# A change to a kernel

A Trainium2 kernel in raw Bass. Each change is traced through the code before it is run; then its result is given, and at the end why.

## The inputs

From the reference program:

~~~python
D_MODEL = 1024
BATCH = 1
SEQ = 1024
DEPTH = 1
CHUNK = 64
HEAD_DIM = 64
NORM_EPS = 1e-6
SB_HEADS = 4
SB_BLOCK = 128
SWA_HEADS = 4
SWA_KV_HEADS = 2
SWA_GROUP = SWA_HEADS // SWA_KV_HEADS
SWA_WINDOW = 128
SWA_WINDOW_CHUNKS = SWA_WINDOW // CHUNK
GLA_HEADS = 4
GLA_DK = 64
GLA_DV = 128
GLA_GATE_RANK = 16
GLA_GATE_TAU = 16.0
SB_W = SB_HEADS * HEAD_DIM
SWA_QW = SWA_HEADS * HEAD_DIM
SWA_KVW = SWA_KV_HEADS * HEAD_DIM
GLA_KW = GLA_HEADS * GLA_DK
GLA_VW = GLA_HEADS * GLA_DV
MIX_W = SB_W + SWA_QW + GLA_VW
IN_SPLITS = (SB_W, SB_W, SB_W, SWA_QW, SWA_KVW, SWA_KVW, GLA_KW, GLA_KW, GLA_VW, GLA_VW, GLA_GATE_RANK)
IN_W = sum(IN_SPLITS)
PEER_HEADS = 8
PEER_KEYS = 128
PEER_EXPERTS = PEER_KEYS * PEER_KEYS
PEER_DQ = 256
PEER_TOPK = 16
PEER_TOKEN_BLOCK = 128
kernel_name = "hybrid_sb_swa_gla_peer_trunk"
F32 = jnp.float32
_drawn_inputs = setup_inputs
def setup_inputs(seed: int = 0) -> dict:
    key = jax.random.key(seed)
    ks = jax.random.split(key, 20)
    n = jax.random.normal
    L, D = DEPTH, D_MODEL
    return {
        "x": n(ks[0], (BATCH, SEQ, D), F32),
        "c": n(ks[1], (BATCH, D), F32),
        "w_ada": n(ks[2], (L, D, 6 * D), F32) * (0.3 * D ** -0.5),
        "b_ada": n(ks[3], (L, 6 * D), F32) * 0.01,
        "g_norm_mix": 1.0 + 0.02 * n(ks[4], (L, D), F32),
        "w_in": n(ks[5], (L, D, IN_W), F32) * D ** -0.5,
        "g_q": 1.0 + 0.02 * n(ks[6], (L, HEAD_DIM), F32),
        "g_k": 1.0 + 0.02 * n(ks[7], (L, HEAD_DIM), F32),
        "sinks": 0.5 * n(ks[8], (L, SWA_HEADS), F32),
        "w_gla_a": n(ks[9], (L, GLA_GATE_RANK, GLA_KW), F32) * GLA_GATE_RANK ** -0.5,
        "b_gla_a": 0.01 * n(ks[10], (L, GLA_KW), F32),
        "g_mix_out": 1.0 + 0.02 * n(ks[11], (L, MIX_W), F32),
        "w_out": n(ks[12], (L, MIX_W, D), F32) * MIX_W ** -0.5,
        "g_norm_ffn": 1.0 + 0.02 * n(ks[13], (L, D), F32),
        "w_peer_q": n(ks[14], (L, D, PEER_HEADS * PEER_DQ), F32) * D ** -0.5,
        "peer_keys": n(ks[15], (L, 2, PEER_KEYS, PEER_DQ // 2), F32) * (PEER_DQ // 2) ** -0.5,
        "peer_u": n(ks[16], (L, PEER_EXPERTS, D), F32) * D ** -0.5,
        "peer_v": n(ks[17], (L, PEER_EXPERTS, D), F32),
    }
def setup_inputs(seed=0):
    import zlib
    import numpy as np
    out = dict(_drawn_inputs(seed))
    spreads = {}
    factors = {'b_ada': 3.414,
     'g_norm_mix': 6.988,
     'g_q': 8.0,
     'g_k': 8.0,
     'sinks': 8.0,
     'w_gla_a': 3.623,
     'b_gla_a': 64.0,
     'g_mix_out': 21.594,
     'g_norm_ffn': 26.198}
    for name, (base, spread) in spreads.items():
        noise = np.random.default_rng([zlib.crc32(name.encode()), seed]).standard_normal(out[name].shape)
        drawn = base * np.exp(spread * noise) if base else spread * noise
        out[name] = __import__('jax').numpy.asarray(drawn.astype(out[name].dtype))
    for name, factor in factors.items():
        out[name] = (out[name] * factor).astype(out[name].dtype)
    return out
~~~

## The kernel

This version passes the check below. Parts that the changes do not touch are left out, as marked.

~~~python
from contextlib import ExitStack
import numpy as np
import concourse.bass as bass
from concourse import mybir
F32 = mybir.dt.float32
F32R = mybir.dt.float32r
BF16 = mybir.dt.bfloat16
U32 = mybir.dt.uint32
ALU = mybir.AluOpType
ACT = mybir.ActivationFunctionType
AX = mybir.AxisListType
LINE = 512
P = 128
T = 1024
NT = T // P
D = 1024
KD = D // P
HALF = 512
EPS = 1e-6
HD = 64
H = 4
DV = 128
CHUNK = 64
# ... lines 24 to 28 left out
TOPK = 16
NEG = -1.0e30
SOFT_LINEAR = 30.0
NFM = 8
TMW = 256
NTM = 7
TM_SBV, TM_SWQ, TM_SWK, TM_SWV, TM_GV, TM_GG = 0, 256, 512, 640, 768, 1280
# ... lines 36 to 42 left out
class Steps:
    def __init__(self, eng, sem):
        self.eng, self.sem, self.n = eng, sem, 0
    def link(self, ins):
        self.n += 1
        ins.then_inc(self.sem, 1)
        self.eng.wait_ge(self.sem, self.n)
TAKEN = []
# ... lines 51 to 59 left out
def allocators(nc, ctx):
    def sb(name, shape, dt=F32):
        return ctx.enter_context(nc.sbuf_tensor(name, shape, dt, align_bytes=LINE if dt is F32R else 32))
    def ps(name, shape, dt=F32):
        return ctx.enter_context(nc.psum_tensor(name, shape, dt))
    def sem(name):
        TAKEN.append(nc.alloc_semaphore(name))
        return TAKEN[-1]
    return sb, ps, sem
class Norm:
    def __init__(self, nc, ctx, k, src, which, hi, lo, tag):
        sb, ps, sem = allocators(nc, ctx)
        self.nc, self.k, self.src, self.which, self.hi, self.lo = nc, k, src, which, hi, lo
# ... lines 73 to 154 left out
def adaln_and_norm(nc, k, d, constants, hi, lo):
    with ExitStack() as ctx:
        sb, ps, sem = allocators(nc, ctx)
# ... lines 158 to 174 left out
        with nc.Block() as block:
            @block.sync
            def _(sp):
                def load_half(i):
                    m, h = halves[i]
                    src = d["w_ada"][:, m * D + h * HALF:m * D + (h + 1) * HALF].rearrange("(k p) n -> p k n", p=P)
# ... lines 181 to 220 left out
            def _(dve):
# ... lines 222 to 229 left out
                def take(i):
                    m, h = halves[i]
                    js = slice(h * HJ, (h + 1) * HJ)
                    dve.wait_ge(row_ready, i + 1)
                    nc.vector.tensor_tensor(masked[:], row[:, i].rearrange("p (j c) -> p j c", j=HJ),
                                            k.ident[:].unsqueeze(1).to_broadcast([P, HJ, P]),
                                            ALU.mult).then_inc(row_taken, 1)
                    dve.wait_ge(row_taken, i + 1)
                    s.link(nc.vector.tensor_reduce(column[:], masked[:], AX.X, ALU.add))
                    if m == 0:
                        s.link(nc.vector.tensor_tensor(k.shift[:, 0, js], column[:], b_col[:, m, js], ALU.add))
                    else:
                        s.link(nc.vector.tensor_tensor(column[:], column[:], b_col[:, m, js], ALU.add))
                        s.link(nc.vector.scalar_tensor_tensor(k.scale[:, 0, js], column[:], 1.0,
                                                              g_col[:, 0, js], ALU.add, ALU.mult))
# ... lines 245 to 253 left out
def project_in(nc, k, d, hi, lo, fm, tm, wide_row):
    with ExitStack() as ctx:
        sb, ps, sem = allocators(nc, ctx)
# ... lines 257 to 265 left out
        part = [wide_row[:, b * HALF:(b + 1) * HALF] for b in range(2)]
# ... lines 267 to 269 left out
        pre, soft, cum = ([spare(at), spare(at + P)] for at in (TM_GV, TM_GV + 2 * P, TM_GG))
# ... lines 271 to 287 left out
        PAIRS = NTM // 2
# ... lines 289 to 302 left out
        def evacuate_act(n):
            kind, j, wide = jobs[n]
            if kind == "fm":
                nc.scalar.wait_ge(done, n + 1)
                nc.scalar.activation(fm[:, j], out[:, n % 2, 0:T], ACT.Copy).then_inc(evacuated, 1)
            elif kind == "lr":
                nc.scalar.wait_ge(done, n + 1)
                nc.scalar.activation(lr, tiles(out[0:RANK, n % 2, 0:T]), ACT.Copy).then_inc(evacuated, 1)
        def evacuate_dve(n):
            kind, j, wide = jobs[n]
            if kind == "pair" and j % 2:
                if j == 1:
                    nc.vector.wait_ge(evacuated, ACT_JOBS)
                for i, t in enumerate(turns):
                    if i < NT - 1:
                        nc.vector.wait_ge(tile_done, (NT - 1) * (j // 2) + i + 1)
                    else:
                        nc.vector.wait_ge(done, n + 1)
                    nc.vector.tensor_copy(tm[:, t, j // 2 * HALF:(j // 2 + 1) * HALF], bank(t)).then_inc(evacuated, 1)
            elif kind == "tm":
                nc.vector.wait_ge(done, n + 1)
                nc.vector.tensor_copy(tm[:, :, j * TMW:(j + 1) * TMW],
                                      out[:, 1].rearrange("p (t c) -> p t c", t=NT)).then_inc(evacuated, 1)
        with nc.Block(no_gpsimd_drain=True) as block:
            @block.sync
            def _(sp):
                def load_late(i):
                    m, h = late[i]
                    for kk in range(KD):
# ... lines 332 to 334 left out
                        src = d["w_ada"][kk * P:(kk + 1) * P, m * D + h * HALF:m * D + (h + 1) * HALF]
                        sp.dma_start(ada[n % BUFS], src).then_inc(ada_in[n % BUFS], 16)
                for n, (kind, j, wide) in enumerate(jobs):
# ... lines 338 to 345 left out
                    if n == 1:
                        for dst, name in ((wa, "w_gla_a"), (ba, "b_gla_col"), (fresh, "chunk_fresh")):
                            src = d[name][:, 0:P] if dst is fresh else d[name]
                            sp.dma_start(dst, src).then_inc(gate_in, 16)
# ... lines 350 to 352 left out
            def _(act):
                def logs(g):
                    act.wait_ge(capped, g + 1)
                    s.link(nc.scalar.activation(soft[g], soft[g], ACT.Exp))
                    nc.scalar.activation(soft[g], soft[g], ACT.Ln, bias=1.0).then_inc(soft_ready, 1)
                def exponentials(g):
                    act.wait_ge(cum_ready, g + 1)
                    nc.scalar.activation(soft[g], cum[g], ACT.Exp, scale=1.0 / TAU).then_inc(e_ready, 1)
                    nc.scalar.activation(pre[g], cum[g], ACT.Exp, scale=-1.0 / TAU).then_inc(e_ready, 1)
# ... lines 362 to 366 left out
                for n, (kind, j, wide) in enumerate(jobs):
                    act.wait_ge(w_arrived[n % 2], 16 * (n // 2 + 1))
                    if n >= 2:
                        act.wait_ge(done, n - 1)
# ... lines 371 to 382 left out
            def _(dve):
                s = Steps(dve, vec)
                def accumulate(i):
                    if i >= 2:
                        dve.wait_ge(row_ready, i - 1)
                    for kk in range(KD):
# ... lines 389 to 393 left out
                        else:
                            dve.wait_ge(ada_used, n)
                            last = nc.vector.scalar_tensor_tensor(part[i % 2], ada[n % BUFS], c, part[i % 2],
                                                                  ALU.mult, ALU.add)
                        last.then_inc(ada_used, 1)
                def take(i):
                    m, h = late[i]
                    which, js, at = m // 3, slice(h * HJ, (h + 1) * HJ), slice(h * HALF, (h + 1) * HALF)
                    row = out[:, (i + 1) % 2, 3 * HALF:4 * HALF]
                    dve.wait_ge(row_ready, i + 1)
                    if m in (2, 5):
                        gate = (k.gate1, k.gate2)[which][:, at]
                        nc.vector.tensor_tensor(gate, gate, row, ALU.subtract).then_inc(row_taken, 1)
                    elif m == 3:
                        nc.vector.tensor_tensor(k.shift[:, which, js], k.b_col[:, m, js], row[:, 0:HJ],
                                                ALU.subtract).then_inc(row_taken, 1)
                    else:
                        s.link(nc.vector.tensor_tensor(column[:], k.b_col[:, m, js], row[:, 0:HJ], ALU.subtract))
                        nc.vector.scalar_tensor_tensor(k.scale[:, which, js], column[:], 1.0, k.g_col[:, which, js],
                                                       ALU.add, ALU.mult).then_inc(row_taken, 1)
                def add_bias(g):
# ... lines 415 to 423 left out
                    nc.vector.tensor_scalar(soft[g], pre[g], -1.0, SOFT_LINEAR, ALU.mult, ALU.min).then_inc(capped, 1)
# ... lines 425 to 430 left out
                def scale_q_and_k(g):
                    dve.wait_ge(e_ready, 3 * g + 3)
                    q, key = tiles(fm[:, 4 + g]), tiles(fm[:, 6 + g])
                    nc.vector.scalar_tensor_tensor(q, q, float(HD) ** -0.5, soft[g], ALU.mult, ALU.mult).then_inc(q_scaled, 1)
                    nc.vector.tensor_tensor(key, key, pre[g], ALU.mult).then_inc(k_scaled, 1)
                for n, (kind, j, wide) in enumerate(jobs):
                    dve.wait_ge(hi_ready, n + 1)
                    if n >= 1:
                        evacuate_dve(n - 1)
                        dve.wait_ge(done, n)
# ... lines 441 to 458 left out
            def _(pe):
                def late_rows(i):
                    m, h = late[i]
                    row = out[:, (i + 1) % 2, 3 * HALF:4 * HALF]
# ... lines 463 to 465 left out
                    if m in (2, 5):
                        mm = nc.tensor.matmul(row, k.neg_ones[:], part[i % 2], start=True, stop=True)
                    else:
                        for j in range(HJ):
                            mm = nc.tensor.matmul(row[:, j:j + 1], part[i % 2][:, j * P:(j + 1) * P], k.neg_ones[:, 0:1],
                                                  start=True, stop=True)
                    mm.then_inc(row_ready, 1)
                def gate_rows(g):
# ... lines 474 to 476 left out
                    for h in range(2):
                        if g:
                            pe.wait_ge(pre_taken, h + 1)
                        nc.tensor.matmul(out[:, h, 2 * HALF:3 * HALF], wa[:, g * P:(g + 1) * P], lr[:, h * NA:(h + 1) * NA],
                                         start=True, stop=True).then_inc(pre_ready, 1)
                for n, (kind, j, wide) in enumerate(jobs):
# ... lines 483 to 489 left out
                    if kind == "pair":
# ... lines 491 to 493 left out
                        for i, t in enumerate(turns):
                            at = slice(t * P, (t + 1) * P)
# ... lines 496 to 502 left out
                            for kk in range(KD // 2):
                                for a in (hi, lo):
                                    nc.tensor.matmul(bank(t), a[:, low_half + kk, at], wh[:, kk],
                                                     start=not last_half and kk == 0 and a is hi, stop=False)
                        pe.wait_ge(lo_ready, n + 1)
                        for i, t in enumerate(turns):
                            at = slice(t * P, (t + 1) * P)
# ... lines 510 to 512 left out
                            if i == NT - 1:
                                mm.then_inc(done, 1)
# ... lines 515 to 519 left out
                    if kind == "tm":
                        pe.wait_ge(evacuated, ACT_JOBS + NT * PAIRS - NT // 2)
                        for t in range(NT):
                            at = slice(t * P, (t + 1) * P)
                            low_weights_last = [(hi, wh), (lo, wh)] * KD + [(hi, wl)] * KD
                            for i, (a, b) in enumerate(low_weights_last):
                                if t == 0 and i == 2 * KD:
                                    pe.wait_ge(lo_ready, n + 1)
                                kk = i // 2 if i < 2 * KD else i - 2 * KD
                                mm = nc.tensor.matmul(out[:, 1, t * TMW:(t + 1) * TMW], a[:, kk, at], b[:, kk],
                                                      start=i == 0, stop=i == 3 * KD - 1)
                    else:
                        for s in range(2):
                            at = slice(s * HALF, (s + 1) * HALF)
                            for i, (a, b) in enumerate([(wh, hi), (wh, lo)] * KD + [(wl, hi)] * KD):
                                if s == 0 and i == 2 * KD:
                                    pe.wait_ge(lo_ready, n + 1)
                                kk = i // 2 if i < 2 * KD else i - 2 * KD
                                mm = nc.tensor.matmul(out[0:wide, n % 2, at], a[:, kk], b[:, kk, at],
                                                      start=i == 0, stop=i == 3 * KD - 1)
                            if s == 0 and 1 <= n <= len(late):
# ... lines 541 to 568 stand in the diff
            map(sem, ("q_scaled", "z_ready", "capped", "e_ready", "l_ready", "p_ready", "run_ready", "logw_ready",
                      "w_ready", "pv_done", "o_out", "sb_vec", "sb_squared", "sb_summed", "sb_rooted", "sb_rstd_ready",
                      "sb_head_summed", "sb_head_rooted", "sb_scaled", "sb_eps_ready"))
        with nc.Block(no_gpsimd_drain=True) as block:
            @block.sync
            def _(sp):
                w_out.load(sp, 0, w_out.first[0])
                clear.part(sp, 1)
                clear.done(sp)
# ... lines 578 to 613 stand in the diff
                scores(1)
                for u in range(len(units)):
                    log_weights(u)
                    if u + 2 < len(units):
                        scores(u + 2)
                    if u >= 1:
                        values(u - 1)
                values(len(units) - 1)
            @block.vector
            def _(dve):
# ... lines 624 to 650 stand in the diff
                                            k.mix_gain[:, at].unsqueeze(1).to_broadcast([P, NT, HD]),
                                            ALU.mult).then_inc(head_summed, 1)
                def sum_rest(m):
                    dve.wait_ge(squared, m + 1)
                    part = square[:, m % 2]
                    nc.vector.tensor_reduce(ssq[:, m, H:2 * H], part[:, 0:H * HD].rearrange("p (g c) -> p g c", g=H),
                                            AX.X, ALU.add)
                    nc.vector.tensor_reduce(ssq[:, m, 2 * H:3 * H],
                                            part[:, H * HD:].rearrange("p (g c) -> p g c", g=H),
                                            AX.X, ALU.add).then_inc(summed, 1)
                cap(0)
                cap(1)
                softplus(0)
                for u in range(len(units)):
                    if u + 1 < len(units):
                        softplus(u + 1)
                    if u + 2 < len(units):
# ... lines 668 to 681 stand in the diff
                part = o[:, :, 0:H * HD].rearrange("p t (g c) -> p t g c", g=H)
                for t in range(NT):
                    nc.vector.tensor_tensor(part[:, t], part[:, t],
# ... lines 685 to 691 stand in the diff
                    nc.gpsimd.tensor_tensor(square[:, m % 2], o[:, m, REST], o[:, m, REST],
                                            ALU.mult).then_inc(squared, 1)
                def scale(m, part):
                    groups = ((o[:, m, H * HD:2 * H * HD], H, k.mix_gain[:, H * HD:2 * H * HD]),
                              (o[:, m, 2 * H * HD:D], 2 * H, tm[:, m, TM_GG:TM_GG + H * DV]))
                    for a, g0, by in groups:
                        if part == 0:
                            heads = a.rearrange("p (g c) -> p g c", g=H)
                            r = rstd[:, m, g0:g0 + H].unsqueeze(2).to_broadcast(list(heads.shape))
                            nc.gpsimd.tensor_tensor(heads, heads, r, ALU.mult).then_inc(scaled, 1)
# ... lines 702 to 709 stand in the diff
                    if 0 <= m < NT:
# ... lines 711 to 740 stand in the diff
                load_exp_and_ln(nc)
# ... lines 742 to 752 stand in the diff
                        act.wait_ge(eps_ready, 1)
                        act.wait_ge(summed, NT)
                        nc.scalar.activation(std[:, :, H:2 * H], ssq[:, :, H:2 * H], ACT.Sqrt, bias=eps[:, 0:1],
                                             scale=1.0 / HD)
                        nc.scalar.activation(std[:, :, 2 * H:], ssq[:, :, 2 * H:], ACT.Sqrt, bias=eps[:, 0:1],
                                             scale=1.0 / DV).then_inc(rooted, 1)
                        load_exp_and_ln(nc)
                act.wait_ge(head_summed, 2 * H - 1)
                nc.scalar.activation(std[:, :, 0:H], ssq[:, :, 0:H], ACT.Sqrt, bias=eps[:, 0:1],
                                     scale=1.0 / HD).then_inc(head_rooted, 1)
def sliding_window(nc, k, d, tm, o):
    W2 = 2 * P
    with ExitStack() as ctx:
        sb, ps, sem = allocators(nc, ctx)
        bias = sb("sw_bias", [P, H, W2])
        sinks = sb("sw_sinks", [P, H])
        qk = sb("sw_qk", [P, 3, T])
# ... lines 770 to 779 left out
        raw = ps("sw_raw", [P, H, W2])
        turned = ps("sw_turned", [P, 2 * H, P])
        out = ps("sw_out", [P, 2, 512])
# ... lines 783 to 790 left out
        def cols(m):
            return slice(0 if m else P, W2)
        with nc.Block(no_gpsimd_drain=True) as block:
# ... lines 794 to 799 left out
            def _(pool):
                pool.wait_ge(gain_in, 16)
                pool.wait_ge(sig_ready, 1)
                for t in range(NT):
                    part = tm[:, t, TM_GG:TM_GG + H * DV]
                    nc.gpsimd.tensor_tensor(part, part, sig[:, t], ALU.mult).then_inc(silu_ready, 1)
                    pool.wait_ge(silu_ready, t + 1)
                    nc.gpsimd.tensor_tensor(part, part, k.mix_gain[:, D - H * DV:D], ALU.mult)
            @block.scalar
            def _(act):
                for j in range(3):
                    act.wait_ge(qk_turned, j + 1)
                    src = (raw if j != 1 else turned)[:].rearrange("p a b -> p (a b)")
                    nc.scalar.activation(qk[:, j], src, ACT.Copy).then_inc(qk_ready, 1)
                nc.scalar.activation(sig[:], tm[:, :, TM_GG:TM_GG + H * DV], ACT.Sigmoid).then_inc(sig_ready, 1)
                for m in range(NT):
                    act.wait_ge(logit_ready, m + 1)
                    for c in range(H):
                        part = logit[:, m % 2, c, cols(m)]
                        last = nc.scalar.activation(part, part, ACT.Exp, bias=below[:, m % 2, c:c + 1],
                                                    accum_out=den[:, m % 3, c:c + 1])
                    last.then_inc(e_ready, 1)
                    nc.scalar.activation(esink[:, m % 3], shifted[:, m % 2], ACT.Exp).then_inc(es_ready, 1)
# ... lines 823 to 828 left out
            def _(dve):
                s = Steps(dve, vec)
                dve.wait_ge(sw_in, 32)
                s.link(nc.vector.tensor_scalar(less_sinks[:], sinks[:], -1.0, None, ALU.mult))
                def finish(m):
# ... lines 834 to 836 left out
                    s.link(nc.vector.tensor_tensor(den[:, m % 3], den[:, m % 3], esink[:, m % 3], ALU.add))
# ... lines 838 to 840 left out
                    src = out[:, b, 0:H * HD].rearrange("p (h c) -> p h c", h=H)
                    nc.vector.tensor_tensor(dst, src, rden[:, b].unsqueeze(2).to_broadcast([P, H, HD]), ALU.mult).then_inc(out_taken, 1)
                for m in range(NT):
# ... lines 844 to 854 left out
                    nc.vector.tensor_tensor(shifted[:, b], sinks[:], below[:, b], ALU.add).then_inc(logit_ready, 1)
# ... lines 856 to 860 left out
            def _(pe):
# ... lines 862 to 870 left out
                def scores(m):
                    if m >= 1:
                        pe.wait_ge(raw_taken, m)
                    for c in range(H):
                        rows = slice(c // 2 * HD, (c // 2 + 1) * HD)
# ... lines 876 to 906 left out
def gated_linear(nc, k, d, fm, tm, decays, o, clear):
    with ExitStack() as ctx:
        sb, ps, sem = allocators(nc, ctx)
# ... lines 910 to 933 left out
        with nc.Block() as block:
# ... lines 935 to 954 left out
            def _(pe):
# ... lines 956 to 960 left out
                def update(n):
                    rows = slice(n % 2 * CHUNK, (n % 2 + 1) * CHUNK)
# ... lines 963 to 969 left out
                def scores(m):
                    if m >= 2:
                        pe.wait_ge(att_ready, m - 1)
                    for h in range(H):
                        rows = slice(h % 2 * HD, (h % 2 + 1) * HD)
# ... lines 975 to 978 left out
                def outputs(m):
# ... lines 980 to 983 left out
                    for h in range(H):
                        rows = slice(h % 2 * HD, (h % 2 + 1) * HD)
                        mm = nc.tensor.matmul(out[:, h % 2, h // 2], att[:, m % 2, h % 2, h // 2], tm[:, m, TM_GV + h * DV:TM_GV + (h + 1) * DV],
                                              start=True, stop=False, skip_group_check=True)
                        for n in (2 * m, 2 * m + 1):
                            if n == 0:
                                continue
                            part = slice(n % 2 * CHUNK, (n % 2 + 1) * CHUNK)
                            mm = nc.tensor.matmul(out[part, h % 2, h // 2], q[rows, h // 2, n * CHUNK:(n + 1) * CHUNK],
                                                  state[rows, n, h // 2], start=False, stop=n % 2 == 1,
                                                  skip_group_check=True)
# ... lines 995 to 1007 left out
            def _(act):
# ... lines 1009 to 1013 left out
                nc.scalar.activation(ssq[:], ssq[:], ACT.Sqrt, bias=eps[:, 0:1], scale=1.0 / HD).then_inc(std_ready, 1)
                for m in range(NT):
                    act.wait_ge(out_ready, m + 1)
                    nc.scalar.activation(o[:, m, 512:T].rearrange("p (g r c) -> p r g c", g=2, r=2), out, ACT.Copy).then_inc(out_taken, 1)
            @block.vector
            def _(dve):
# ... lines 1020 to 1026 left out
                for t in range(NT):
                    dve.wait_ge(square_ready, t + 1)
                    nc.vector.tensor_reduce(ssq[:, t], square[:, t % 2], AX.X, ALU.add).then_inc(ssq_ready, 1)
                dve.wait_ge(gl_in, 32)
                def advance(n):
# ... lines 1032 to 1034 left out
                    for g in range(2):
                        for r in range(2):
                            rows = slice(r * HD, (r + 1) * HD)
# ... lines 1038 to 1040 left out
                            else:
                                last = nc.vector.scalar_tensor_tensor(state[rows, n + 1, g], state[rows, n, g],
# ... lines 1043 to 1056 left out
def split_in_place(nc, ctx, name, shape, side="left"):
    start = -(-nc.sbuf_base // LINE) * LINE
    raw = ctx.enter_context(nc.sbuf_tensor(name, shape, F32, side=side, align_bytes=LINE))
    low = nc.alloc_sbuf_tensor_at(name + "_low", shape, F32R, offset=nc.sbuf_top if side == "right" else start)
    return raw, low
class Clear:
# ... lines 1063 to 1065 left out
        sb, _, sem = allocators(nc, ctx)
# ... lines 1067 to 1070 left out
    def part(self, sp, which):
# ... lines 1072 to 1076 left out
    def done(self, sp):
# ... lines 1078 to 1084 left out
def project_out_and_norm(nc, k, d, o, w_out, x1, his, los, load_ahead):
    with ExitStack() as ctx:
        sb, ps, sem = allocators(nc, ctx)
# ... lines 1088 to 1107 left out
        units = [(s, 2 * p + b) for p in range(NT // 2) for s in range(2) for b in range(2)]
        ends = [units.index((1, t)) for t in range(NT)]
        def rows(a, t):
# ... lines 1111 to 1271 left out
class Ahead:
    def __init__(self, nc, ctx, d, hi, lo, acts, tag, inputs):
        sb, ps, sem = allocators(nc, ctx)
        self.nc, self.src, self.hi, self.lo, self.acts = nc, d["peer_u"], hi, lo, acts
        self.u, self.uhi, self.ulo = inputs.u, inputs.uhi, inputs.ulo
        self.out = sb(tag + "act", [P, 2, TA])
        self.ps = ps(tag + "dots", [P, 2, TA])
# ... lines 1279 to 1282 left out
    def load(self, sp, n, c):
        src = self.src[n] if isinstance(n, int) else self.src[bass.ds(n, 1)].rearrange("a p k i -> (a p) k i")
# ... lines 1285 to 1303 left out
    def split_low(self, dve, n, c, first):
# ... lines 1305 to 1307 left out
        for kk in (slice(0, KD // 2), slice(KD // 2, KD)):
            last = self.nc.vector.scalar_tensor_tensor(self.ulo[:, c, kk], self.uhi[:, c, kk].bitcast(F32), -1.0,
# ... lines 1310 to 1329 left out
class ExpertInputs:
    def __init__(self, nc, ctx, d):
        sem = allocators(nc, ctx)[2]
        def sb(name, shape, dt=F32):
            return ctx.enter_context(nc.sbuf_tensor(name, shape, dt, side="right", align_bytes=LINE if dt is F32R else 32))
# ... lines 1335 to 1342 left out
    def load_u(self, sp, n, c):
        src = self.d["peer_u"][n] if isinstance(n, int) else \
            self.d["peer_u"][bass.ds(n, 1)].rearrange("a p k i -> (a p) k i")
        sp.dma_start(self.u[:, c], src).then_inc(self.u_in[c], 16)
    def load_v(self, sp, n, c):
        src = self.d["peer_v"][n] if isinstance(n, int) else \
# ... lines 1349 to 1353 left out
    def low_u(self, dve, n, c):
        dve.wait_ge(self.uhi_ready, n + 1)
        for kk in (slice(0, KD // 2), slice(KD // 2, KD)):
            last = self.nc.vector.scalar_tensor_tensor(self.ulo[:, c, kk], self.uhi[:, c, kk].bitcast(F32), -1.0,
# ... lines 1358 to 1362 left out
class RouteInputs:
    def __init__(self, nc, ctx, d):
        sb, ps, sem = allocators(nc, ctx)
# ... lines 1366 to 1372 left out
def route(nc, k, d, hi, lo, sparse, acts, scratch, inputs, stream):
# ... lines 1374 to 1379 left out
    with ExitStack() as ctx:
        sb, ps, sem = allocators(nc, ctx)
# ... lines 1382 to 1386 left out
        before = sb("ro_before", [P, NB_TILES, TOPK])
# ... lines 1388 to 1402 left out
        half = sb("ro_half", [P, 2, NT, TOPK])
# ... lines 1404 to 1420 left out
        with nc.Block(no_gpsimd_drain=True) as block:
# ... lines 1422 to 1475 left out
            def _(pe):
# ... lines 1477 to 1503 left out
                def head(h, first):
# ... lines 1505 to 1520 left out
            def _(act):
# ... lines 1522 to 1524 left out
                def head(h, first, last):
# ... lines 1526 to 1573 left out
            def _(dve):
# ... lines 1575 to 1600 left out
                def head(h, first, final=False):
# ... lines 1602 to 1607 left out
                    def top16(values, at, source, left, lows, ending=0):
                        for i in range(2):
                            src = left if i else source
                            part = slice(8 * i, 8 * i + 8)
# ... lines 1612 to 1631 left out
                    for part, a, z, wide in ((cand[:, :, 0:WIDE], 0, ROWS, TOPK), (cand[:, :, WIDE:], ROWS, TOPK, SHORT)):
                        last = nc.vector.tensor_tensor(part.rearrange("p t (a b) -> p t a b", b=wide),
# ... lines 1634 to 1662 left out
                def link(ins):
                    links[0] += 1
                    ins.then_inc(vec, 1)
                    dve.wait_ge(vec, links[0])
                    dve.nop(nofuse=True)
# ... lines 1668 to 1692 left out
def experts(nc, k, d, hi, lo, total, scratch, acts, sparse, x1, result, stream):
# ... lines 1694 to 1700 left out
    with ExitStack() as ctx:
        sb, ps, sem = allocators(nc, ctx)
# ... lines 1703 to 1725 left out
        rows = d["peer_v"].rearrange("a i d -> (a i) d")
        places = acts[:].rearrange("a i t -> (a i t)").unsqueeze(1)
        picks, weights, gates = (a[:].rearrange("p q t -> p (q t)") for a in (sparse.place, pick, sparse.gate))
        which = sparse.row[:].rearrange("p q t -> p (q t)")
# ... lines 1730 to 1737 left out
        with nc.Block(no_gpsimd_drain=True) as block:
# ... lines 1739 to 1877 left out
            def _(dve):
# ... lines 1879 to 1954 left out
                def finish(t):
                    if t in range(NA, NA + HELD // 2):
                        for half in range(2):
                            at = slice(half * HALF, (half + 1) * HALF)
                            last = nc.vector.tensor_tensor(total[:, t, at], held[:, 2 * (t - NA) + half],
# ... lines 1960 to 1981 left out
        def sb(name, shape, dt=F32):
            return ctx.enter_context(nc.sbuf_tensor(name, shape, dt, side="right"))
# ... lines 1984 to 1993 left out
        sb, ps, sem = allocators(nc, ctx)
        k = Kept()
        k.ident = sb("ident", [P, P])
# ... lines 1997 to 2098 left out
~~~

## The check

Each version is built for the chip and then run in the instruction-level simulator with its race detector on. The run must end, and the outputs must be finite and agree with the reference within bounds. A version can fail by a data race, a semaphore race, a deadlock, NaN or inf, wrong values, a read of memory that it has not written, or a refusal by the build. The simulator fills memory that was never written with NaN and refuses most reads of bytes that still belong to an earlier tile.

## Change 1, to the kernel above

~~~diff
--- before.py
+++ after.py
@@ -541,28 +541,40 @@
                                 late_rows(n - 1)
                     mm.then_inc(done, 1)
 def stick_breaking(nc, k, d, fm, tm, o, w_out, clear):
-    units = [(h, j) for h in range(H) for j in range(NT - 1, -1, -1)]
+    HQ = NT // 2
+    PAIRS = H // 2
+    units = [(pair, half, j) for pair in range(PAIRS) for half in (1, 0) for j in range(HQ * half + HQ - 1, -1, -1)]
+    EACH = len(units) // PAIRS
     REST = slice(H * HD, D)
-    SQRT_AT = NT + 1
+    SQRT_AT = 5
     SCALE_AT = SQRT_AT + 3
     assert SCALE_AT + 2 * NT <= len(units)
     DEPTH = 3
-    def banks(j0):
-        a = j0 * P
-        return [(x, y) for x, y in ((a, HALF), (max(a, HALF), T)) if x < y]
+    def first_column(u):
+        pair, half, j = units[u]
+        return max(j - HQ * half, 0) * P
+    def diagonal(u):
+        pair, half, j = units[u]
+        return slice((j - HQ * half) * P, (j - HQ * half + 1) * P) if j >= HQ * half else None
+    def carried(u):
+        pair, half, j = units[u]
+        return max(j + 1 - HQ * half, 0) * P
+    runs = [0]
+    for unit in units:
+        runs.append(runs[-1] + (unit[2] > 0))
     with ExitStack() as ctx:
         sb, ps, sem = allocators(nc, ctx)
-        soft = sb("sb_soft", [P, DEPTH, T])
-        sp_sb = sb("sb_p", [P, 2, T])
-        run = sb("sb_run", [P, 2, T])
-        w = sb("sb_w", [P, 2, T])
+        soft = sb("sb_soft", [P, DEPTH, 2, HALF])
+        sp_sb = sb("sb_p", [P, 2, 2, HALF])
+        run = sb("sb_run", [P, 2, 2, HALF])
+        w = sb("sb_w", [P, 2, 2, HALF])
         square = sb("sb_square", [P, 2, D - H * HD])
         head_square = sb("sb_head_square", [P, NT, HD])
         ssq = sb("sb_ssq", [P, NT, 3 * H])
         std = sb("sb_std", [P, NT, 3 * H])
         rstd = sb("sb_rstd", [P, NT, 3 * H])
         eps = sb("sb_eps", [P, 1])
-        z = ps("sb_z", [P, DEPTH, T])
+        z = ps("sb_z", [P, DEPTH, 2, HALF])
         out = ps("sb_out", [P, 2, HALF])
         q_scaled, z_ready, capped, e_ready, l_ready, p_ready, run_ready, logw_ready, w_ready, pv_done, o_out, vec, \
             squared, summed, rooted, rstd_ready, head_summed, head_rooted, scaled, eps_ready = \
@@ -578,36 +590,45 @@
             @block.tensor
             def _(pe):
                 def scores(u):
-                    h, j = units[u]
-                    rows = slice((h % 2) * HD, (h % 2 + 1) * HD)
+                    pair, half, j = units[u]
+                    a = first_column(u)
                     if u >= DEPTH:
                         pe.wait_ge(w_ready, u - DEPTH + 1)
-                    for a, b in banks(j):
-                        mm = nc.tensor.matmul(z[:, u % DEPTH, a:b], fm[rows, 2 + h // 2, j * P:(j + 1) * P],
-                                              fm[rows, h // 2, a:b], start=True, stop=False, skip_group_check=True)
+                    for head in range(2):
+                        rows = slice(head * HD, (head + 1) * HD)
+                        mm = nc.tensor.matmul(z[:, u % DEPTH, head, a:], fm[rows, 2 + pair, j * P:(j + 1) * P],
+                                              fm[rows, pair, half * HALF + a:(half + 1) * HALF],
+                                              start=True, stop=False, skip_group_check=True)
                     mm.then_inc(z_ready, 1)
                 def log_weights(u):
-                    h, j = units[u]
+                    pair, half, j = units[u]
+                    a, own = first_column(u), diagonal(u)
                     pe.wait_ge(p_ready, u + 1)
-                    for a, b in banks(j):
-                        nc.tensor.matmul(z[:, u % DEPTH, a:b], k.neg_tri[:], sp_sb[:, u % 2, a:b], start=False,
-                                         stop=False, skip_group_check=True)
-                    if j < NT - 1:
-                        pe.wait_ge(run_ready, h * (NT - 1) + NT - 1 - j)
-                        for a, b in banks(j + 1):
-                            nc.tensor.matmul(z[:, u % DEPTH, a:b], k.neg_ones[:], run[:, u % 2, a:b], start=False,
+                    for head in range(2):
+                        if own is not None:
+                            nc.tensor.matmul(z[:, u % DEPTH, head, own], k.ident[:], k.sb_far[:], start=False,
                                              stop=False, skip_group_check=True)
-                    nc.tensor.matmul(z[:, u % DEPTH, j * P:(j + 1) * P], k.ident[:], k.sb_far[:], start=False,
-                                     stop=True, skip_group_check=True).then_inc(logw_ready, 1)
+                        mm = nc.tensor.matmul(z[:, u % DEPTH, head, a:], k.neg_tri[:], sp_sb[:, u % 2, head, a:],
+                                              start=False, stop=carried(u) >= HALF, skip_group_check=True)
+                    if carried(u) < HALF:
+                        pe.wait_ge(run_ready, runs[u])
+                        for head in range(2):
+                            mm = nc.tensor.matmul(z[:, u % DEPTH, head, carried(u):], k.neg_ones[:],
+                                                  run[:, u % 2, head, carried(u):], start=False, stop=True,
+                                                  skip_group_check=True)
+                    mm.then_inc(logw_ready, 1)
                 def values(u):
-                    h, j = units[u]
+                    pair, half, j = units[u]
                     pe.wait_ge(w_ready, u + 1)
-                    if j == NT - 1 and h >= 2:
-                        pe.wait_ge(o_out, h - 1)
-                    for n in range(NT - 1, j - 1, -1):
-                        mm = nc.tensor.matmul(out[:, h % 2, n * HD:(n + 1) * HD], w[:, u % 2, n * P:(n + 1) * P],
-                                              tm[:, j, TM_SBV + h * HD:TM_SBV + (h + 1) * HD],
-                                              start=j == NT - 1, stop=j == 0, skip_group_check=True)
+                    if pair and u % EACH == 0:
+                        pe.wait_ge(o_out, 2 * pair)
+                    for n in range(HQ * half + HQ - 1, max(j, HQ * half) - 1, -1):
+                        for head in range(2):
+                            h = 2 * pair + head
+                            mm = nc.tensor.matmul(out[:, head, n * HD:(n + 1) * HD],
+                                                  w[:, u % 2, head, (n - HQ * half) * P:(n - HQ * half + 1) * P],
+                                                  tm[:, j, TM_SBV + h * HD:TM_SBV + (h + 1) * HD],
+                                                  start=j == NT - 1, stop=j == 0, skip_group_check=True)
                     mm.then_inc(pv_done, 1)
                 pe.wait_ge(q_scaled, 1)
                 scores(0)
@@ -624,27 +645,35 @@
                 s = Steps(dve, vec)
                 nc.vector.memset(eps[:], EPS).then_inc(eps_ready, 1)
                 def cap(u):
-                    j = units[u][1]
+                    a = first_column(u)
                     dve.wait_ge(z_ready, u + 1)
-                    nc.vector.tensor_scalar(soft[:, u % DEPTH, j * P:T], z[:, u % DEPTH, j * P:T], SOFT_LINEAR, None,
+                    nc.vector.tensor_scalar(soft[:, u % DEPTH, :, a:], z[:, u % DEPTH, :, a:], SOFT_LINEAR, None,
                                             ALU.min).then_inc(capped, 1)
                 def softplus(u):
-                    h, j = units[u]
+                    a, own = first_column(u), diagonal(u)
                     dve.wait_ge(l_ready, u + 1)
                     if u >= 2:
                         dve.wait_ge(logw_ready, u - 1)
-                        done = (u - 2) // NT * (NT - 1) + min((u - 2) % NT + 1, NT - 1)
-                        dve.wait_ge(run_ready, done)
-                    s.link(nc.vector.tensor_tensor(sp_sb[:, u % 2, j * P:T], z[:, u % DEPTH, j * P:T],
-                                                   soft[:, u % DEPTH, j * P:T], ALU.max))
-                    nc.vector.tensor_tensor(sp_sb[:, u % 2, j * P:(j + 1) * P], sp_sb[:, u % 2, j * P:(j + 1) * P],
-                                            k.sb_near[:], ALU.mult).then_inc(p_ready, 1)
+                        if runs[u - 1]:
+                            dve.wait_ge(run_ready, runs[u - 1])
+                    last = nc.vector.tensor_tensor(sp_sb[:, u % 2, :, a:], z[:, u % DEPTH, :, a:],
+                                                   soft[:, u % DEPTH, :, a:], ALU.max)
+                    if own is not None:
+                        s.link(last)
+                        last = nc.vector.tensor_tensor(sp_sb[:, u % 2, :, own], sp_sb[:, u % 2, :, own],
+                                                       k.sb_near[:].unsqueeze(1).to_broadcast([P, 2, P]), ALU.mult)
+                    last.then_inc(p_ready, 1)
+                def take(pair):
+                    dve.wait_ge(pv_done, EACH * (pair + 1))
+                    for head in range(2):
+                        h = 2 * pair + head
+                        nc.vector.tensor_copy(o[:, :, h * HD:(h + 1) * HD],
+                                              out[:, head].rearrange("p (t c) -> p t c", t=NT)).then_inc(o_out, 1)
                 def head_out(h):
-                    src = out[:, h % 2].rearrange("p (t c) -> p t c", t=NT)
                     at = slice(h * HD, (h + 1) * HD)
-                    dve.wait_ge(pv_done, NT * (h + 1))
-                    nc.vector.tensor_copy(o[:, :, at], src).then_inc(o_out, 1)
                     dve.wait_ge(o_out, h + 1)
+                    if h:
+                        dve.wait_ge(head_summed, 2 * h)
                     s.link(nc.vector.tensor_tensor(head_square[:], o[:, :, at], o[:, :, at], ALU.mult))
                     nc.vector.tensor_reduce(ssq[:, :, h], head_square[:], AX.X, ALU.add).then_inc(head_summed, 1)
                     nc.vector.tensor_tensor(o[:, :, at], o[:, :, at],
@@ -668,14 +697,19 @@
                         if u >= 1:
                             dve.wait_ge(p_ready, u)
                         cap(u + 2)
-                    if u % NT == 2 and u > NT:
-                        head_out(u // NT - 1)
-                    if 1 <= u <= NT:
-                        sum_rest(u - 1)
+                    if u == EACH:
+                        take(0)
+                    if u in (EACH + 1, EACH + 2):
+                        head_out(u - EACH - 1)
+                    if 1 <= u <= NT // 2:
+                        sum_rest(2 * u - 2)
+                        sum_rest(2 * u - 1)
                     if u == SQRT_AT + 2:
                         dve.wait_ge(rooted, 1)
                         nc.vector.reciprocal(rstd[:, :, H:], std[:, :, H:]).then_inc(rstd_ready, 1)
-                head_out(H - 1)
+                take(1)
+                head_out(2)
+                head_out(3)
                 dve.wait_ge(head_rooted, 1)
                 s.link(nc.vector.reciprocal(rstd[:, :, 0:H], std[:, :, 0:H]))
                 dve.wait_ge(head_summed, 2 * H)
@@ -685,7 +719,6 @@
                                             rstd[:, t, 0:H].unsqueeze(2).to_broadcast([P, H, HD]), ALU.mult)
             @block.gpsimd
             def _(pool):
-                n = 0
                 def squares(m):
                     if m >= 2:
                         pool.wait_ge(summed, m - 1)
@@ -702,8 +735,9 @@
                         else:
                             nc.gpsimd.tensor_tensor(a, a, by, ALU.mult)
                 def extra(u):
-                    if u < NT:
-                        squares(u)
+                    if u < NT // 2:
+                        squares(2 * u)
+                        squares(2 * u + 1)
                     m, part = divmod(u - SCALE_AT, 2)
                     if u == SCALE_AT:
                         pool.wait_ge(rstd_ready, 1)
@@ -711,30 +745,27 @@
                         if part:
                             pool.wait_ge(scaled, 2 * m + 2)
                         scale(m, part)
-                for u, (h, j) in enumerate(units):
+                for u, (pair, half, j) in enumerate(units):
                     if j == 0:
                         extra(u)
                         continue
+                    own, c = diagonal(u), carried(u)
                     pool.wait_ge(p_ready, u + 1)
                     if u >= 1:
                         pool.wait_ge(logw_ready, u)
-                    own = slice(j * P, (j + 1) * P)
-                    copy = nc.gpsimd.tensor_copy(run[:, (u + 1) % 2, own], sp_sb[:, u % 2, own])
-                    if j < NT - 1:
-                        if n:
-                            pool.wait_ge(run_ready, n)
-                        nc.gpsimd.tensor_tensor(run[:, (u + 1) % 2, (j + 1) * P:T], run[:, u % 2, (j + 1) * P:T],
-                                                sp_sb[:, u % 2, (j + 1) * P:T], ALU.add).then_inc(run_ready, 1)
-                    else:
-                        copy.then_inc(run_ready, 1)
-                    n += 1
+                    if own is not None:
+                        last = nc.gpsimd.tensor_copy(run[:, (u + 1) % 2, :, own], sp_sb[:, u % 2, :, own])
+                    if c < HALF:
+                        pool.wait_ge(run_ready, runs[u])
+                        last = nc.gpsimd.tensor_tensor(run[:, (u + 1) % 2, :, c:], run[:, u % 2, :, c:],
+                                                       sp_sb[:, u % 2, :, c:], ALU.add)
+                    last.then_inc(run_ready, 1)
                     extra(u)
             @block.scalar
             def _(act):
                 def log1p(u):
-                    j = units[u][1]
                     act.wait_ge(capped, u + 1)
-                    part = soft[:, u % DEPTH, j * P:T]
+                    part = soft[:, u % DEPTH, :, first_column(u):]
                     nc.scalar.activation(part, part, ACT.Exp).then_inc(e_ready, 1)
                     act.wait_ge(e_ready, u + 1)
                     nc.scalar.activation(part, part, ACT.Ln, bias=1.0).then_inc(l_ready, 1)
@@ -742,11 +773,12 @@
                 nc.scalar.activation(fm[:, 0:2], fm[:, 0:2], ACT.Copy, scale=float(HD) ** -0.5).then_inc(q_scaled, 1)
                 log1p(0)
                 log1p(1)
-                for u, (h, j) in enumerate(units):
+                for u in range(len(units)):
+                    a = first_column(u)
                     act.wait_ge(logw_ready, u + 1)
                     if u >= 2:
                         act.wait_ge(pv_done, u - 1)
-                    nc.scalar.activation(w[:, u % 2, j * P:T], z[:, u % DEPTH, j * P:T], ACT.Exp).then_inc(w_ready, 1)
+                    nc.scalar.activation(w[:, u % 2, :, a:], z[:, u % DEPTH, :, a:], ACT.Exp).then_inc(w_ready, 1)
                     if u + 2 < len(units):
                         log1p(u + 2)
                     if u == SQRT_AT:
~~~

### Trace

1. The diff in order.
   - Header: `units` becomes (pair, half, j), with `HQ`=4, `PAIRS`=2 and `EACH`. `SQRT_AT` goes 9→5, and `first_column`, `diagonal`, `carried` and `runs` are new.
   - Buffers: `soft`, `sp_sb`, `run`, `w` and `z` get a head axis, with T split as 2×512.
   - Tensor queue: `scores`, `log_weights` (the `sb_far` product moves first, and `run_ready` waits on `runs[u]`) and `values` (`o_out` wait, both heads).
   - Vector queue: `cap`, `softplus`, new `take`, `head_out` with a `head_summed` wait, two `sum_rest` per unit, and a new tail.
   - Pool: two `squares` per unit, and a run update with optional copy and add.
   - Scalar queue: `log1p` and the weight Exp over both heads.

2. Unit list. Half 1 has j=7..0 and half 0 has j=3..0, so `EACH`=12 and there are 24 units. `SCALE_AT`=8 and 8+16=24 ≤ 24, so the assert holds. `runs`: runs[1]=1, runs[7]=7, runs[8]=7, runs[9]=8, runs[12]=10, runs[13]=11. Helpers: u=0 (j=7) has a=384, own 384:512, carried 512. u=3 (j=4) has a=0, own 0:128, carried 128. u=4 (j=3) has a=0, own None, carried 0. u=8 (half 0, j=3) has a=384, carried 512. This covers exactly the causal blocks.

3. Space. Each buffer keeps its byte count. `z` is 12 KiB, 6 banks, and `out` is 2, so all 8 banks are used as before. Each (slot, head) is one whole bank, and no matmul exceeds 512 columns.

4. Scores. Head 0 uses rows 0:64 and head 1 rows 64:128, two row tiles issued back to back. Do they meet in one bank? `z[:, u % DEPTH, head, a:]` gives each head its own 2 KiB bank, so the row-tile collision in the Trainium skill's PSUM page does not arise. Operands: `fm[rows, 2 + pair]` and `fm[rows, pair]` equal the former h//2 and h%2. Slot reuse waits `w_ready` u-2. That follows the Exp read, which follows `logw_ready` and `p_ready`, so the vector reads are over too.

5. Log weights. Is every accumulated column already started? The `start=True` write covers a:512. Own starts at a, the triangle covers a:512, and carried ≥ a. All of them add. Adding `sb_far` first leaves unmasked entries unchanged and masked ones hugely negative, so the Exp result is 0. The last triangle stops when carried is 512, otherwise the `neg_ones` product stops. `mm` is always the last one issued, and matmuls complete in order.

6. Run chain. For u=0 the pool copies 384:512 to slot 1 and increments. For u=1 (j=6, own 256:384, c=384) it reads slot 1 at 384:512, which was written, after `run_ready` ≥ 1. For u=3 it writes 0:128 and 128:512, and u=4 reads 0:512. For u=8 it writes slot 1 at 384:512, last written by u=6, with no `run_ready` wait. Is that ordered? `logw_ready` ≥ 8 means `log_weights(7)` finished, and that waited for `run_ready` ≥ 7, unit 6's add. u=12 closes likewise through runs[11]=10. Every j>0 unit takes at least one branch, so `last` is always set. Slot (u+1)%2 is read by `log_weights(u-1)`, and `logw_ready` ≥ u covers it.

7. `sp_sb` reuse. `softplus(u)` overwrites unit u-2's slot. `logw_ready` ≥ u-1 covers the matmul, and `run_ready` ≥ runs[u-1] counts every pool reader through u-2. For u=9, unit 7 has j=0 and no pool read, and runs[8]=7 is enough. Without a diagonal, the max itself increments `p_ready`. With one, `s.link` separates the in-place mask multiply. There is one PSUM input per instruction. `cap(u+2)` reuses soft slot (u-1)%3 after `p_ready` ≥ u.

8. Values. `start=j == NT - 1` is now true only in half 1, at n=7. Do half 0's outputs n=3..0 ever get started? The first matmul at u=0 clears that head's entire bank (PSUM page), and columns 0:256 are untouched until u=8. Their first write therefore finds clear bits and overwrites. n=6..4 do the same in half 1. At u=12 the clear recurs after `o_out` ≥ 2. The w slices start at (max(j,4·half)−4·half)·128 = a, so all were written. The w slot waits `pv_done` u-1.

9. Could `take(0)` deadlock? The vector queue reaches it at u=12, after `softplus(13)` and `cap(14)`. It needs `pv_done` 12, from `values(11)`, issued in tensor iteration 12 after `log_weights(12)` and `scores(14)`. Those need `p_ready` 13 (already issued at u=11) and `w_ready` 12. `values(12)`, in tensor iteration 13, waits for `o_out` 2, which `take(0)` gives. `softplus(13)` precedes the take, so `log_weights(13)` is not blocked. No cycle exists. Both `out` banks are then read with no matmul writing them.

10. `head_out`. h=0 and 1 run at u=13 and 14, and h=2 and 3 at the end after `pv_done` 24. Each head adds 2 to `head_summed`. The wait 2h protects `head_square` from reuse. The scalar wait of 7 is met by head 3's reduce, and the final vector wait is 8. The in-place gain multiply follows the linked square.

11. Squares and Sqrt. Pool u=0 does m=0,1. At u=1 m=2 waits `summed` 1 and m=3 waits 2, both from vector u=1. That iteration's `softplus(2)` needs only `run_ready` 1. At u=2, `softplus(3)` needs 2, incremented by pool u=1 before its squares. Last, vector u=4 does m=6,7 using pool u=3, making `summed` 8. Scalar u=5 waits for that after issuing `log1p(7)`. Vector u=7 waits `rooted`, and its `softplus(8)` needs `log1p(8)` from scalar u=6, after the Sqrt. Pool u=8 then waits `rstd_ready`. Scaling fills u=8..23, m=0..7 with both parts, including the j=0 units through `extra(u)`.

12. Names. `banks` and the pool's `n` have no remaining user in the printed code. The mask broadcast `[P, 2, P]` matches both slices.

13. Weighing. No fault was found. The riskiest new access is half 0's accumulation into `out` without its own start, closed by the whole-bank clear at j=7 and the disjoint columns. Next is the pool's unguarded copy at u=8, closed through `logw_ready`. The forecast is a clean run with matching values.

Verdict before the run: it passes the check (chance of passing: 88 in 100).

### Result

The version failed with a data race.

~~~text
RaceCondition: Single-core race (core 0)
WRITE(po_w_second) without proper synchronization with prior op READ(tm) which is Pool instruction #124, but this WRITE is only synchronized with Pool instructions through #122. The current op is SDMA packets on HWDGE queue of SP (qSPDynamicHW) engines 0,1,2,3,4,5,6,7,8,9,10,11,12,13,14,15 (#127 on engine 0).
Prior Instruction I-4144 :  PL TensorTensor out=[dt.float32@mix_out_set+7680:[[8192, 128], [1, 512]]] in=[dt.float32@mix_out_set+7680:[[8192, 128], [1, 512]], dt.float32@tm_set+13824:[[14336, 128], [1, 512]]] op=AluOpType.mult 
Current Instruction I-4345 :  SP DMACopy out=[dt.float32@po_w_second_set:[[4096, 128], [512, 8], [1, 512]]] in=[dt.float32@w_out_dram_set+512:[[1024, 128], [131072, 8], [1, 512]]] queue=qSPDynamicHW mode=Copy oob_is_err=True cce_op=AluOpType.bypass single_packet=False ant_dge_precooked=True  update:S[w_out_arrived1]+=16
~~~

## Trying a fix

The SP load of `po_w_second` overwrites bytes of `tm` that Pool #124 may still be reading. Its offsets 7680 = 7*1024+512 and 13824 = 7*1792+1280 name the second product of `scale(7, 1)`. Only #122 is covered: it ends `scale(7, 0)`, and Pool waits for `scaled` at 16. `SQRT_AT = 5` gives `SCALE_AT` 8; with 24 units, part 1 of m=7 falls on u=23, the last. Before, it fell on u=27 of 32, with waited-for run updates behind it. Now #123 and #124 increment nothing, and `no_gpsimd_drain=True` likely leaves the block's end without a drain for Pool. The repair tried here is to make Pool wait for both products. Starting one unit earlier would not do, since u=23 has j=0 and no run update.

~~~diff
--- before.py
+++ after.py
@@ -734,5 +734,7 @@
                             nc.gpsimd.tensor_tensor(heads, heads, r, ALU.mult).then_inc(scaled, 1)
                         else:
-                            nc.gpsimd.tensor_tensor(a, a, by, ALU.mult)
+                            product = nc.gpsimd.tensor_tensor(a, a, by, ALU.mult)
+                            if m == NT - 1:
+                                product.then_inc(scaled, 1)
                 def extra(u):
                     if u < NT // 2:
@@ -762,4 +764,5 @@
                     last.then_inc(run_ready, 1)
                     extra(u)
+                pool.wait_ge(scaled, 2 * NT + 2)
             @block.scalar
             def _(act):
~~~

`scaled` reaches 16 after `scale(7, 0)`, and the last two products raise it to 18, which Pool awaits before it leaves the block. No earlier threshold changes, because both increments follow the wait for 16. Nothing in that tail waits on another engine, so no deadlock arises, and the buffers are unchanged. The same wait covers Pool's last writes of `o`. The remaining risk is a second race or a wrong value that this early stop hid. Chance of passing: 88 in 100.

The patched version passed the check.

The run confirms that two increments of `scaled` and a wait for 18 close the race, and that it hid no second failure; the patched version was not run on a chip. The patch cures the fault: Pool gives up only leaving the block with its last two products outstanding. What `no_gpsimd_drain=True` leaves out was inferred. `sliding_window` ends its Pool work with an unincremented multiply in such a block; whether later lines cover it is not shown.

## Why change 1 failed

The deciding rule, from the Trainium skill's PSUM page, is that a sequencer moves on once earlier instructions are dispatched, not completed. Reaching the end of a block that does not drain therefore says nothing of a product that nobody waits for. Before the change, Pool's `run_ready` waits at u=29 and u=30 covered adds issued after the last multiply.

A chip is exposed too: weights may overwrite gains still being read. Whether timing makes that happen was not run.

The trace in hindsight. Step 11 is where the fault was missed. Its counts hold, but it wrote "Scaling fills u=8..23, m=0..7 with both parts" and stopped there. Step 2 had also accepted "8+16=24 ≤ 24, so the assert holds". Both checked that the work fits, and neither asked who learns that the last instruction has completed.

The bare multiply and `no_gpsimd_drain=True` are both printed, and `project_out_and_norm` is shown taking `o`, so the missing wait could be found by reading. That `po_w_second` reuses the bytes of `tm` is shown only by the message.

Step 13's forecast of a clean run was false. It named the accumulation without its own start and the copy at u=8 as the riskiest places. Their closures recount correctly, and the patched version passed with both left as they were.

To carry over. When a change shortens a loop or moves side work into its last iteration, and the block ends without a drain, check that a completion wait still covers the engine's final instructions, in that engine or in whichever one next touches their bytes, since the passing code may have relied on later incremented work.
